# Attention B: a separate, deeper rotation for the high and low probability operands, with the matching index and wait changes on the PE, ACT and DVE

A Trainium2 kernel in raw Bass, reviewed for correctness before it was run.

## The reference

~~~python
import jax, jax.numpy as jnp
from jax import lax
import numpy as np
D_MODEL = 1024
BATCH = 1
SEQ = 2048
DEPTH = 1
CHUNK = 64
HEAD_DIM = 64
N_HEADS_A = 8
KV_A = 2
GROUP_A = N_HEADS_A // KV_A
WINDOW = 128
WINDOW_CHUNKS = WINDOW // CHUNK
N_HEADS_B = 8
Q_BLOCK = 128
WIDTH_A = N_HEADS_A * HEAD_DIM
WIDTH_B = N_HEADS_B * HEAD_DIM
MIX_WIDTH = WIDTH_A + WIDTH_B
D_FF = ((8 * D_MODEL + 3 * 256 - 1) // (3 * 256)) * 256
SPLITS = (WIDTH_A, KV_A * HEAD_DIM, KV_A * HEAD_DIM, WIDTH_B, WIDTH_B, WIDTH_B, N_HEADS_B)
IN_COLS = sum(SPLITS)
EPS = 1e-6
ATTN_SCALE = HEAD_DIM ** -0.5
NEG_INF = -1e30
kernel_name = 'hybrid_swa_sink_fox_adaln_block'
def rms_norm(x, g):
    xf = x.astype(jnp.float32)
    y = xf * lax.rsqrt(jnp.mean(xf * xf, axis=-1, keepdims=True) + EPS)
    return (y * g.astype(jnp.float32)).astype(x.dtype)
def alibi_slopes(n_heads):
    return jnp.exp2(-8.0 * (jnp.arange(n_heads, dtype=jnp.float32) + 1.0) / n_heads)
def swa_sink_attention(q, k, v, sinks, slopes):
    B, S = q.shape[0], q.shape[1]
    n_chunks = S // CHUNK
    band = WINDOW_CHUNKS * CHUNK
    qc = q.reshape(B, n_chunks, CHUNK, KV_A, GROUP_A, HEAD_DIM)
    def band_of(t):
        tc = t.reshape(B, n_chunks, CHUNK, KV_A, HEAD_DIM)
        tp = jnp.pad(tc, ((0, 0), (WINDOW_CHUNKS - 1, 0), (0, 0), (0, 0), (0, 0)))
        return jnp.concatenate([tp[:, w:w + n_chunks] for w in range(WINDOW_CHUNKS)], axis=2)
    kb, vb = band_of(k), band_of(v)
    scores = jnp.einsum('bnqkgd,bnskd->bnkgqs', qc, kb).astype(jnp.float32) * ATTN_SCALE
    qi = jnp.arange(CHUNK)[:, None]
    kj = jnp.arange(band)[None, :]
    dist = jnp.abs(qi - kj + (WINDOW_CHUNKS - 1) * CHUNK).astype(jnp.float32)
    alibi = -slopes.reshape(KV_A, GROUP_A, 1, 1) * dist
    chunk_idx = jnp.arange(n_chunks)[:, None]
    valid = (chunk_idx - (WINDOW_CHUNKS - 1) + kj // CHUNK) >= 0
    scores = jnp.where(valid[None, :, None, None, None, :], scores + alibi, NEG_INF)
    sink = sinks.astype(jnp.float32).reshape(KV_A, GROUP_A, 1, 1)
    m = jnp.maximum(scores.max(axis=-1, keepdims=True), sink)
    p = jnp.exp(scores - m)
    denom = p.sum(axis=-1, keepdims=True) + jnp.exp(sink - m)
    probs = (p / denom).astype(v.dtype)
    out = jnp.einsum('bnkgqs,bnskd->bnqkgd', probs, vb)
    return out.reshape(B, S, WIDTH_A)
def forgetting_attention(q, k, v, log_f):
    B, S = q.shape[0], q.shape[1]
    n_blocks = S // Q_BLOCK
    F = jnp.cumsum(log_f, axis=1)
    Fk = jnp.transpose(F, (0, 2, 1))
    key_pos = jnp.arange(S)
    def block(i):
        start = i * Q_BLOCK
        qb = lax.dynamic_slice_in_dim(q, start, Q_BLOCK, axis=1)
        Fq = lax.dynamic_slice_in_dim(F, start, Q_BLOCK, axis=1)
        s = jnp.einsum('bqhd,bshd->bhqs', qb, k).astype(jnp.float32) * ATTN_SCALE
        s = s + (jnp.transpose(Fq, (0, 2, 1))[..., None] - Fk[:, :, None, :])
        q_pos = start + jnp.arange(Q_BLOCK)
        s = jnp.where(key_pos[None, :] <= q_pos[:, None], s, NEG_INF)
        p = jax.nn.softmax(s, axis=-1).astype(v.dtype)
        return jnp.einsum('bhqs,bshd->bqhd', p, v)
    out = lax.map(block, jnp.arange(n_blocks))
    return jnp.transpose(out, (1, 0, 2, 3, 4)).reshape(B, S, WIDTH_B)
def setup_inputs(seed: int = 0) -> dict:
    key = jax.random.key(seed)
    ks = jax.random.split(key, 16)
    nrm = jax.random.normal
    D = D_MODEL
    return {
        'x': nrm(ks[0], (BATCH, SEQ, D), jnp.float32),
        'c': nrm(ks[1], (BATCH, D), jnp.float32),
        'w_ada': nrm(ks[2], (DEPTH, D, 6 * D), jnp.float32) * D ** -0.5,
        'b_ada': 0.02 * nrm(ks[3], (DEPTH, 6 * D), jnp.float32),
        'g_norm_mix': 1.0 + 0.02 * nrm(ks[4], (DEPTH, D), jnp.float32),
        'w_in': nrm(ks[5], (DEPTH, D, IN_COLS), jnp.float32) * D ** -0.5,
        'b_forget': jax.random.uniform(ks[6], (DEPTH, N_HEADS_B), jnp.float32, 1.0, 4.0),
        'sinks': 0.5 * nrm(ks[7], (DEPTH, N_HEADS_A), jnp.float32),
        'g_grp_a': 1.0 + 0.02 * nrm(ks[8], (DEPTH, WIDTH_A), jnp.float32),
        'g_grp_b': 1.0 + 0.02 * nrm(ks[9], (DEPTH, WIDTH_B), jnp.float32),
        'w_out': nrm(ks[10], (DEPTH, MIX_WIDTH, D), jnp.float32) * MIX_WIDTH ** -0.5,
        'g_norm_ffn': 1.0 + 0.02 * nrm(ks[11], (DEPTH, D), jnp.float32),
        'w_gate_up': nrm(ks[12], (DEPTH, D, 2 * D_FF), jnp.float32) * D ** -0.5,
        'w_down': nrm(ks[13], (DEPTH, D_FF, D), jnp.float32) * D_FF ** -0.5,
        'g_final': 1.0 + 0.02 * nrm(ks[14], (D,), jnp.float32),
    }
def reference(x, c, w_ada, b_ada, g_norm_mix, w_in, b_forget, sinks, g_grp_a, g_grp_b,
              w_out, g_norm_ffn, w_gate_up, w_down, g_final):
    B, S, D = x.shape
    slopes = alibi_slopes(N_HEADS_A)
    split_idx = list(np.cumsum(SPLITS)[:-1])
    c_act = jax.nn.silu(c)
    for l in range(DEPTH):
        mod = c_act @ w_ada[l] + b_ada[l]
        shift_a, scale_a, gate_a, shift_f, scale_f, gate_f = [m[:, None, :] for m in jnp.split(mod, 6, axis=-1)]
        h = rms_norm(x, g_norm_mix[l]) * (1.0 + scale_a) + shift_a
        proj = h @ w_in[l]
        qa, ka, va, qb, kb, vb, f_logit = jnp.split(proj, split_idx, axis=-1)
        qa = qa.reshape(B, S, N_HEADS_A, HEAD_DIM)
        ka = ka.reshape(B, S, KV_A, HEAD_DIM)
        va = va.reshape(B, S, KV_A, HEAD_DIM)
        qb = qb.reshape(B, S, N_HEADS_B, HEAD_DIM)
        kb = kb.reshape(B, S, N_HEADS_B, HEAD_DIM)
        vb = vb.reshape(B, S, N_HEADS_B, HEAD_DIM)
        log_f = jax.nn.log_sigmoid(f_logit.astype(jnp.float32) + b_forget[l].astype(jnp.float32))
        ya = swa_sink_attention(qa, ka, va, sinks[l], slopes)
        yb = forgetting_attention(qb, kb, vb, log_f)
        y = jnp.concatenate([rms_norm(ya, g_grp_a[l]), rms_norm(yb, g_grp_b[l])], axis=-1)
        x = x + gate_a * (y @ w_out[l])
        h = rms_norm(x, g_norm_ffn[l]) * (1.0 + scale_f) + shift_f
        g, u = jnp.split(h @ w_gate_up[l], 2, axis=-1)
        x = x + gate_f * ((jax.nn.silu(g) * u) @ w_down[l])
    return rms_norm(x, g_final)
_drawn_inputs = setup_inputs
def setup_inputs(seed=0):
    import zlib
    import numpy as np
    out = dict(_drawn_inputs(seed))
    spreads = {}
    factors = {'g_norm_mix': 4.794,
     'sinks': 8.0,
     'g_grp_a': 7.115,
     'g_grp_b': 7.728,
     'g_norm_ffn': 4.846,
     'g_final': 2.917}
    for name, (base, spread) in spreads.items():
        noise = np.random.default_rng([zlib.crc32(name.encode()), seed]).standard_normal(out[name].shape)
        drawn = base * np.exp(spread * noise) if base else spread * noise
        out[name] = __import__('jax').numpy.asarray(drawn.astype(out[name].dtype))
    for name, factor in factors.items():
        out[name] = (out[name] * factor).astype(out[name].dtype)
    return out
~~~

## The kernel before

This version passed the check below.

Parts that the change does not touch are left out, as marked.

~~~python
from contextlib import ExitStack
import concourse.bass as bass
from concourse import mybir
from concourse.alu_op_type import AluOpType as ALU
F32 = mybir.dt.float32
F32R = mybir.dt.float32r
ACT = mybir.ActivationFunctionType
AXX = mybir.AxisListType.X
P = 128
D = 1024
S = 2048
HD = 64
HA, KVA, HB = 8, 2, 8
GA = HA // KVA
WA, WB = HA * HD, HB * HD
DFF = 2816
EPS = 1e-6
START = 128
SCALE = HD ** -0.5
INV_SCALE = 8.0
NEG = -1e30
DT = D // P
RT = S // P
RG = 512
NRG = S // RG
TPG = RG // P
FT = DFF // P
# ... lines 28 to 30 left out
IN_COLS = FG0 + HB
PT = FG0 // P
NOW = 2
BAND = 192
V_BADA, V_GMIX, V_GFFN, V_GFIN, V_GGRP = 0, 48, 56, 64, 72
V_ROWS = 80
class Core:
# ... lines 38 to 46 left out
    def sbuf(self, name, shape, dt=F32, stack=None):
        return (stack or self.stack).enter_context(self.nc.sbuf_tensor(name, shape, dt))
    def banks(self, name, n, stack):
        return [stack.enter_context(self.nc.psum_tensor(f"{name}{i}", [P, RG], F32)) for i in range(n)]
    def sem(self, name):
        self.stage_sems.append(self.nc.alloc_semaphore(name=name))
# ... lines 53 to 70 left out
def stage_modulation(k, c, w_ada, vectors, ident_in, ones_in):
    nc = k.nc
    CH = NOW * D // RG
# ... lines 74 to 135 left out
def stage_input_norm(k, x, eps, h_hi, h_lo, stack):
    nc = k.nc
    NS = 2 * TPG
    with ExitStack() as st:
# ... lines 140 to 147 left out
        squared, rms_ready, rstd_ready, x_scaled = (k.sem("n_" + n) for n in ("squared", "rms", "rstd", "scaled"))
        tr_done, h_ready, hi_ready, lo_ready = (k.sem("n_" + n) for n in ("t", "h", "hi", "lo"))
        x_rows = x.rearrange("o (t p) d -> (o t) p d", p=P)
        start_counts(k)
        with nc.Block() as block:
# ... lines 153 to 193 left out
            def _(dve):
                with dve.Fori(0, NRG // 2) as i:
                    for r in range(2):
# ... lines 197 to 204 left out
                        for t in range(DT):
                            n = r * DT + t
                            dve.wait_ge(h_ready, START + i * 2 * DT + n + 1)
                            nc.vector.tensor_copy(h_hi[:, t, rows], h[n % 2][:, :]).then_inc(hi_ready, 1)
                            dve.wait_ge(hi_ready, START + i * 2 * DT + n + 1)
                            nc.vector.tensor_sub(h_lo[:, t, rows], h[n % 2][:, :], f32(h_hi[:, t, rows]))\
                              .then_inc(lo_ready, 1)
def split_product(nc, out, w_hi, w_lo, a_hi, a_lo, first, last):
    nc.tensor.matmul(out, w_hi, a_hi, start=first, stop=False)
    nc.tensor.matmul(out, w_hi, a_lo, start=False, stop=False)
    return nc.tensor.matmul(out, w_lo, a_hi, start=False, stop=last)
def stage_projection(k, w_in, b_forget, w_ada, h_hi, h_lo, proj, nf_dram):
    nc = k.nc
    with ExitStack() as st:
# ... lines 219 to 229 left out
        CH = (6 - NOW) * D // (2 * (PT // 2 - 1))
# ... lines 231 to 240 left out
        with nc.Block() as block:
            @block.sync
            def _(sp):
# ... lines 244 to 254 left out
                with sp.Fori(0, PT // 2 - 1) as i:
                    loads(i, True)
                loads(PT // 2 - 1, False)
            @block.tensor
            def _(pe):
# ... lines 260 to 285 left out
            def _(act):
# ... lines 287 to 300 left out
                with act.Fori(0, PT // 2) as i:
                    for s in range(2):
                        act.wait_ge(saved[s], START + i * 16)
                        for r in range(NRG):
                            act.wait_ge(done[s], START + i * NRG + r + 1)
                            nc.scalar.activation(out[s][:, r * RG:(r + 1) * RG], acc[s][r][:, :], ACT.Copy)\
                              .then_inc(copied[s], 1)
                        act.wait_ge(copied[s], START + (i + 1) * NRG)
# ... lines 309 to 330 left out
                nc.vector.tensor_scalar(logit, logit, -INV_SCALE, None, ALU.mult).then_inc(f_dve, 1)
                def multiply(i, s):
                    n = i * 2 + s
                    to = part[:, bass.ds(n * CH, CH)]
                    dve.wait_ge(a_ld[s], START + (i + 1) * 16)
                    nc.vector.tensor_scalar(to, w_a[s][:, 0, :], k.c_act[:, 0:1], None, ALU.mult).then_inc(a_used, 1)
                    for t in range(1, DT):
                        dve.wait_ge(a_used, START + n * DT + t)
                        nc.vector.scalar_tensor_tensor(to, w_a[s][:, t, :], k.c_act[:, t:t + 1], to, ALU.mult, ALU.add)\
                          .then_inc(a_used, 1)
                with dve.Fori(1, PT // 2) as i:
                    for s in range(2):
                        split(i, s)
                        multiply(i - 1, s)
                dve.wait_ge(a_col, START + 1)
                n, late = NOW * DT, (6 - NOW) * DT
                nc.vector.tensor_add(k.mod[:, n:n + late], acc[0][0][:, 0:late], k.cols[:, V_BADA + n:V_BADA + n + late])\
                  .then_inc(a_mod, 1)
                dve.wait_ge(a_mod, START + 1)
                nc.vector.scalar_tensor_tensor(k.a_ffn[:, :], k.mod[:, 4 * DT:5 * DT], 1.0, k.cols[:, V_GFFN:V_GFFN + DT],
                                               ALU.add, ALU.mult).then_inc(a_mod, 1)
def stage_attention_b(k, proj, nf_dram, mask_in, y):
    nc = k.nc
    NP = HB // 2
    units = [(hh, g) for hh in range(2) for g in (3, 2, 1, 0)]
    NU, UH = len(units), len(units) // 2
    n_tiles = [TPG * (g + 1) for _, g in units]
    K0 = [sum(n_tiles[:u]) for u in range(NU + 1)]
    NK, NT = K0[-1], NU * TPG
    SB, TB = 3, 3
    PIECES = 6
    with ExitStack() as st:
        qk_in = k.sbuf("bqk_in", [P, S], stack=st)
        v_in = k.sbuf("bv_in", [HD, S], stack=st)
        q_st = [k.sbuf(f"bq{s}", [P, S], F32R, stack=st) for s in range(2)]
        k_hi = [k.sbuf(f"bk_hi{s}", [P, S], F32R, stack=st) for s in range(2)]
        k_lo = [k.sbuf(f"bk_lo{s}", [P, S], F32R, stack=st) for s in range(2)]
        v_st = [k.sbuf(f"bv{s}", [P, RT, P], F32R, stack=st) for s in range(2)]
        nf = [k.sbuf(f"b_nf{s}", [P, S], stack=st) for s in range(2)]
        pf = [k.sbuf(f"b_pf{s}", [P, RT], stack=st) for s in range(2)]
        bias = [k.sbuf(f"b_bias{s}", [P, S], stack=st) for s in range(2)]
        mask = k.sbuf("b_mask", [P, P], stack=st)
        prob = [[k.sbuf(f"b_p{s}_{t}", [P, S], stack=st) for t in range(TPG)] for s in range(2)]
        mx = k.sbuf("b_mx", [P, TPG], stack=st)
        m8 = k.sbuf("b_m8", [P, 2], stack=st)
        neg_m = k.sbuf("b_neg_m", [P, 2], stack=st)
        den = k.sbuf("b_den", [P, 2, TPG], stack=st)
        rden = k.sbuf("b_rden", [P, TPG], stack=st)
        pt_hi = [k.sbuf(f"b_pt_hi{s}", [P, RG], F32R, stack=st) for s in range(TB)]
        pt_lo = [k.sbuf(f"b_pt_lo{s}", [P, RG], F32R, stack=st) for s in range(TB)]
        ot = k.sbuf("b_ot", [P, RG], stack=st)
        y_half = k.sbuf("b_y_half", [P, TPG, HD], stack=st)
        y_sum = k.sbuf("b_y_sum", [P, TPG, HD], stack=st)
        y_out = k.sbuf("b_y_out", [P, RT, 2 * HD], stack=st)
        sc = k.banks("b_sc", SB, st)
        tp = k.banks("b_tp", TB, st)
        oacc = k.banks("b_oacc", 1, st)[0]
        yt = k.banks("b_yt", 1, st)[0]
        vt = yt
        names = ("mask_in", "sc_done", "sc_used", "bias_row", "bias_ready", "mx", "neg_m", "exp", "tp_done",
                 "hi_ready", "lo_ready", "o_done", "ot_ready", "yt_done", "half", "ysum", "y_ready", "rden")
        (mask_ld, sc_done, sc_used, bias_row, bias_ready, mx_ready, neg_ready, exp_done, tp_done, hi_ready, lo_ready,
         o_done, ot_ready, yt_done, half_ready, sum_ready, y_ready, rden_ready) = (k.sem("b_" + n) for n in names)
        y_saved = k.sem("b_y_saved")
        passed = k.sems("b_passed", 3)
        nf_ld = k.sems("b_nf_in", 2)
        names = ("qk_in", "v_in", "qk_hi", "qk_ready", "pf", "vt_done", "v_hi", "v_lo")
        qk_ld, v_ld, qk_hi, qk_ready, pf_ready, vt_done, v_hi, v_lo = (k.sem("b_" + n) for n in names)
        def tiles_to(u):
            return K0[u + 1] if u >= 0 else K0[u + 1 + NU] - NK
        def turn(i, prepare, step, end):
            for u in range(NU):
                for m in range(n_tiles[u]):
                    step(i, u, m)
                    if u % UH == 1 and 1 <= m < 1 + PIECES:
                        hh = 1 - u // UH
                        prepare(i * 2 + (1 if hh else 2), hh, m - 1, i * NK + (0 if hh else K0[UH]),
                                i * NT + (0 if hh else UH * TPG), i + (1 if hh else 2), i * NU + (0 if hh else UH))
            end(i)
# ... lines 410 to 416 left out
        with nc.Block() as block:
# ... lines 418 to 435 left out
            def _(pool):
                pool.wait_ge(mask_ld, START + 16)
                with pool.Fori(0, NP) as i:
                    for u, (hh, g) in enumerate(units):
# ... lines 440 to 442 left out
                        for t in range(TPG):
                            n, q = u * TPG + t, g * TPG + t
                            ub, tb = (n - 2) // TPG, (n - 2) % TPG
                            c = tiles_to(ub - 1) + (tb + 1) * (units[ub][1] + 1)
                            wait_apart(pool, passed[0], sc_used, START + i * NK + c)
                            b = bias[n % 2]
                            nc.gpsimd.tensor_scalar(b[:, 0:(q + 1) * P], nf[hh][:, 0:(q + 1) * P], 1.0, pf[hh][:, q:q + 1],
# ... lines 450 to 454 left out
            def _(pe):
# ... lines 456 to 466 left out
                def scores(i, u, m):
                    hh, g = units[u]
                    t, c = m // (g + 1), m % (g + 1)
                    q, n = g * TPG + t, K0[u] + m
                    if u % UH == 0 and m == 0:
                        pe.wait_ge(qk_ready, START + i * 4 + hh * 2 + 2)
                    w = RG if c < g else (t + 1) * P
                    pe.wait_ge(sc_used, START + i * NK + (n - SB + 1 if n >= SB else 0))
                    a, b = slice(q * P, (q + 1) * P), slice(c * RG, c * RG + w)
                    nc.tensor.matmul(sc[n % SB][:, 0:w], q_st[hh][:, a], k_hi[hh][:, b], start=True, stop=False)
                    nc.tensor.matmul(sc[n % SB][:, 0:w], q_st[hh][:, a], k_lo[hh][:, b], start=False, stop=True)\
                      .then_inc(sc_done, 1)
                def transposes(i, u, j):
                    g, n = units[u][1], K0[u] + j
                    if j == 0:
                        pe.wait_ge(exp_done, START + i * NT + (u + 1) * TPG)
                    pe.wait_ge(lo_ready, START + i * NK + n - TB + 1)
                    for t in range(max(0, j - g * TPG), TPG):
                        last = nc.tensor.transpose(tp[n % TB][:, t * P:(t + 1) * P],
                                                   prob[u % 2][t][:, j * P:(j + 1) * P], k.ident[:, :])
                    last.then_inc(tp_done, 1)
                def products(i, u, j):
                    hh, g = units[u]
                    n = K0[u] + j
                    c0 = max(0, j - g * TPG) * P
                    if j == 0:
                        pe.wait_ge(ot_ready, START + i * NU + u)
                        if u % UH == 0:
                            pe.wait_ge(v_lo, START + i * 4 + hh * 2 + 2)
                    pe.wait_ge(lo_ready, START + i * NK + n + 1)
                    nc.tensor.matmul(oacc[:, c0:RG], v_st[hh][:, j, :], pt_hi[n % TB][:, c0:RG], start=(j == 0), stop=False)
                    nc.tensor.matmul(oacc[:, c0:RG], v_st[hh][:, j, :], pt_lo[n % TB][:, c0:RG],
                                     start=False, stop=(j == n_tiles[u] - 1)).then_inc(o_done, 1)
                def finish(i, u):
                    pe.wait_ge(ot_ready, START + i * NU + u + 1)
                    pe.wait_ge(sum_ready, START + i * NU + u)
                    pe.wait_ge(v_lo, START + i * 4 + (4 if u < UH else 6))
                    for t in range(TPG):
                        last = nc.tensor.transpose(yt[:, t * P:(t + 1) * P], ot[:, t * P:(t + 1) * P], k.ident[:, :])
                    last.then_inc(yt_done, 1)
                waiting = []
                def part(i, u, js):
                    for j in js:
                        transposes(i, u, j)
                        waiting.append((u, j))
                        if len(waiting) > 2:
                            products(i, *waiting.pop(0))
                    if not js and waiting:
                        products(i, *waiting.pop(0))
                def step(i, u, m):
                    if u == 0 and m == 0:
                        scores(i, u, m)
                    if m + 1 < n_tiles[u]:
                        scores(i, u, m + 1)
                    elif u + 1 < NU:
                        scores(i, u + 1, 0)
                    if m == 3 and u >= 2:
                        finish(i, u - 2)
                    part(i, u - 1, share(u, m))
                def end(i):
                    part(i, NU - 1, range(n_tiles[NU - 1]))
# ... lines 528 to 531 left out
                for piece in range(PIECES):
                    prepare(0, 0, piece, 0, 0, 1, 0)
                with pe.Fori(0, NP) as i:
                    turn(i, prepare, step, end)
            @block.scalar
            def _(act):
                def prepare(m, hh, piece, tiles, biases, loads, outputs):
                    b = piece - 2 if piece in (2, 3) else -1
                    if b < 0:
                        return
                    act.wait_ge(vt_done, START + m * 2 + b + 1)
                    act.wait_ge(o_done, START + tiles)
                    nc.scalar.activation(v_st[hh][:, b * 8:(b + 1) * 8, 0:HD],
                                         vt[:, :].rearrange("p (j d) -> p j d", d=HD), ACT.Copy).then_inc(v_hi, 1)
                def exps(i, n):
                    u, t = n // TPG, n % TPG
                    w = (units[u][1] * TPG + t + 1) * P
                    if t == 0:
                        act.wait_ge(rden_ready, START + i * NU + u - 1)
                    act.wait_ge(neg_ready, START + i * NT + n + 1)
                    nc.scalar.activation(prob[u % 2][t][:, 0:w], prob[u % 2][t][:, 0:w], ACT.Exp,
                                         bias=neg_m[:, n % 2:n % 2 + 1], scale=SCALE,
                                         accum_out=den[:, u % 2, t:t + 1]).then_inc(exp_done, 1)
                def part(i, u, js):
                    g = units[u][1]
                    for j in js:
                        n = K0[u] + j
                        c0 = max(0, j - g * TPG) * P
                        act.wait_ge(tp_done, START + i * NK + n + 1)
                        act.wait_ge(o_done, START + i * NK + n - 1)
                        nc.scalar.activation(pt_hi[n % TB][:, c0:RG], tp[n % TB][:, c0:RG], ACT.Copy).then_inc(hi_ready, 1)
                def copy_out(i, u):
                    act.wait_ge(o_done, START + i * NK + K0[u + 1])
                    act.wait_ge(yt_done, START + i * NU + u)
                    nc.scalar.activation(ot[:, :], oacc[:, :], ACT.Copy).then_inc(ot_ready, 1)
                def finish(i, u):
                    act.wait_ge(yt_done, START + i * NU + u + 1)
                    act.wait_ge(sum_ready, START + i * NU + u)
                    nc.scalar.activation(y_half[:, :, :], yt[:, :].rearrange("p (t c) -> p t c", c=P)[:, :, HD:P],
                                         ACT.Copy).then_inc(half_ready, 1)
                def step(i, u, m):
                    t, c = m // (units[u][1] + 1), m % (units[u][1] + 1)
                    if m == 2 and u >= 2:
                        copy_out(i, u - 2)
                    part(i, u - 1, share(u, m))
                    if c == 0 and (u or t):
                        exps(i, u * TPG + t - 1)
                    if m == 3 and u >= 2:
                        finish(i, u - 2)
                def end(i):
                    exps(i, NT - 1)
                    part(i, NU - 1, range(2))
                    copy_out(i, NU - 2)
                    part(i, NU - 1, range(2, n_tiles[NU - 1]))
                    finish(i, NU - 2)
                    copy_out(i, NU - 1)
                    finish(i, NU - 1)
                    act.wait_ge(y_ready, START + (i + 1) * NU)
                    act.dma_start(y[:, bass.ds(WA + i * P, P)].rearrange("(t p) c -> p t c", p=P), y_out[:, :, :])\
                       .then_inc(y_saved, 16)
# ... lines 592 to 597 left out
            def _(dve):
                def prepare(m, hh, piece, tiles, biases, loads, outputs):
# ... lines 600 to 617 left out
                    if b >= 0:
                        dve.wait_ge(v_hi, START + m * 2 + b + 1)
                        v = v_st[hh][:, b * 8:(b + 1) * 8, :]
                        nc.vector.tensor_sub(v[:, :, HD:P], vt[:, :].rearrange("p (j d) -> p j d", d=HD),
                                             f32(v[:, :, 0:HD])).then_inc(v_lo, 1)
                def logits(i, u, m):
                    g = units[u][1]
                    t, c = m // (g + 1), m % (g + 1)
                    n, x = u * TPG + t, K0[u] + m
                    if c == 0:
                        dve.wait_ge(bias_ready, START + i * NT + n + 1)
                    if m == 0:
                        dve.wait_ge(tp_done, START + i * NK + tiles_to(u - 2))
                    w = RG if c < g else (t + 1) * P
                    cols = slice(c * RG, c * RG + w)
                    wait_apart(dve, passed[1], sc_done, START + i * NK + x + 1)
                    nc.vector.tensor_tensor_reduce(out=prob[u % 2][t][:, cols], in0=sc[x % SB][:, 0:w],
                                                   in1=bias[n % 2][:, cols], scale=1.0, scalar=INV_SCALE * NEG,
                                                   op0=ALU.add, op1=ALU.max, accum_out=mx[:, c:c + 1]).then_inc(sc_used, 1)
                    if c == g:
                        dve.wait_ge(sc_used, START + i * NK + x + 1)
                        nc.vector.reduce_max(m8[:, n % 2:n % 2 + 1], mx[:, 0:g + 1], AXX).then_inc(mx_ready, 1)
                        dve.wait_ge(mx_ready, START + i * NT + n + 1)
                        dve.wait_ge(exp_done, START + i * NT + n - 1)
                        nc.vector.tensor_scalar(neg_m[:, n % 2:n % 2 + 1], m8[:, n % 2:n % 2 + 1], -SCALE, None,
                                                ALU.mult).then_inc(neg_ready, 1)
                def part(i, u, js):
                    g = units[u][1]
                    for j in js:
                        n = K0[u] + j
                        c0 = max(0, j - g * TPG) * P
                        dve.wait_ge(hi_ready, START + i * NK + n + 1)
                        nc.vector.tensor_sub(pt_lo[n % TB][:, c0:RG], tp[n % TB][:, c0:RG], f32(pt_hi[n % TB][:, c0:RG]))\
                          .then_inc(lo_ready, 1)
                def inverse(i, u):
                    dve.wait_ge(exp_done, START + i * NT + (u + 1) * TPG)
                    dve.wait_ge(y_ready, START + i * NU + u)
                    nc.vector.reciprocal(rden[:, :], den[:, u % 2, :]).then_inc(rden_ready, 1)
                def finish(i, u):
                    hh, g = units[u]
                    dve.wait_ge(half_ready, START + i * NU + u + 1)
                    nc.vector.tensor_add(y_sum[:, :, :], yt[:, :].rearrange("p (t c) -> p t c", c=P)[:, :, 0:HD],
                                         y_half[:, :, :]).then_inc(sum_ready, 1)
                    dve.wait_ge(sum_ready, START + i * NU + u + 1)
                    dve.wait_ge(rden_ready, START + i * NU + u + 1)
                    if u == 0:
                        dve.wait_ge(y_saved, START + i * 16)
                    nc.vector.tensor_tensor(y_out[:, g * TPG:(g + 1) * TPG, hh * HD:(hh + 1) * HD], y_sum[:, :, :],
                                            rden[:, :].unsqueeze(2).to_broadcast([P, TPG, HD]), ALU.mult)\
                      .then_inc(y_ready, 1)
                waiting = []
                def step(i, u, m):
                    if m == 0 and u >= 2:
                        inverse(i, u - 2)
                    logits(i, u, m)
                    js = share(u, m)
                    while waiting:
                        part(i, *waiting.pop(0))
                    part(i, u - 1, js[:-1])
                    waiting.append((u - 1, js[-1:]))
                    if m == 3 and u >= 2:
                        finish(i, u - 2)
# ... lines 680 to 691 left out
def stage_attention_a(k, proj, band_in, sinks, y):
    nc = k.nc
    NC, NL = 8, 4
    with ExitStack() as st:
# ... lines 696 to 700 left out
        v_in = k.sbuf("av_in", [HD, S], stack=st)
        v_st = k.sbuf("av", [P, RT, P], F32R, stack=st)
        band = k.sbuf("a_band", [P, GA, BAND], stack=st)
        sink = k.sbuf("a_sink", [P, GA], stack=st)
# ... lines 705 to 707 left out
        rden = k.sbuf("a_rden", [P, 4, GA], stack=st)
        pt_hi = [k.sbuf(f"a_pt_hi{s}", [P, RG], F32R, stack=st) for s in range(4)]
        pt_lo = [k.sbuf(f"a_pt_lo{s}", [P, RG], F32R, stack=st) for s in range(4)]
        ot = [k.sbuf(f"a_ot{s}", [P, RG], stack=st) for s in range(2)]
        y_half = k.sbuf("a_y_half", [P, GA, HD], stack=st)
        y_sum = k.sbuf("a_y_sum", [P, GA, HD], stack=st)
        y_out = [k.sbuf(f"a_y_out{s}", [P, GA, HD], stack=st) for s in range(2)]
        sc = [st.enter_context(nc.psum_tensor(f"a_sc{s}", [P, GA, 2 * P], F32)) for s in range(2)]
        tp = k.banks("a_tp", 2, st)
        oacc = k.banks("a_oacc", 1, st)[0]
        yt = k.banks("a_yt", 1, st)[0]
        vt = tp
        qk_ld = k.sems("a_qk_in", NL)
        v_ld, band_ld, qk_hi, qk_ready = (k.sem("a_" + n) for n in ("v_in", "band_in", "qk_hi", "qk_ready"))
        vt_done, v_hi, v_lo, zeroed = (k.sem("a_" + n) for n in ("vt_done", "v_hi", "v_lo", "zeroed"))
        names = ("sc_done", "logits", "mx", "m", "neg_m", "exp", "sink_e", "den", "rden", "tp_done",
                 "hi_ready", "lo_ready", "o_done", "ot_ready", "yt_done", "half", "ysum", "y_ready")
        (sc_done, logits, mx_ready, m_ready, neg_ready, exp_done, sink_done, den_ready, rden_ready, tp_done,
         hi_ready, lo_ready, o_done, ot_ready, yt_done, half_ready, sum_ready, y_ready) = (k.sem("a_" + n) for n in names)
        y_saved = k.sems("a_y_saved", 2)
        k_split, passed, pool_passed = k.sem("a_k_split"), k.sem("a_passed"), k.sem("a_pool_passed")
        tiles = [(j, a) for j in range(RT) for a in ((1,) if j == 0 else (0, 1))]
        T0 = [sum(1 for x, _ in tiles if x < j) for j in range(RT + 1)]
        NK = T0[-1]
# ... lines 732 to 734 left out
        with nc.Block() as block:
# ... lines 736 to 790 left out
            def _(pe):
                with pe.Fori(0, KVA) as i:
                    for b in range(2):
                        pe.wait_ge(v_ld, START + (i + 1) * 16)
                        pe.wait_ge(lo_ready, START + i * NK)
                        wait_apart(pe, passed, v_lo, START + i * 2)
                        for j in range(8):
# ... lines 798 to 800 left out
                    def scores(j):
                        pe.wait_ge(qk_ready, START + i * NC + j * NC // RT + 1)
                        pe.wait_ge(logits, START + i * RT + j - 1)
                        c0 = HD if j else P
                        keys = slice((j - 1) * P + c0, (j + 1) * P)
                        for g in range(GA):
                            q = q_st[:, g, j * P:(j + 1) * P]
                            nc.tensor.matmul(sc[j % 2][:, g, c0:], q, k_hi[:, keys], start=True, stop=False)
                            last = nc.tensor.matmul(sc[j % 2][:, g, c0:], q, k_lo[:, keys], start=False, stop=True)
                        last.then_inc(sc_done, 1)
                    def probs_t(j):
# ... lines 812 to 815 left out
                        for n, a in mine(j):
                            pe.wait_ge(lo_ready, START + i * NK + (n - 1 if n >= 2 else 0))
                            for g in range(GA):
                                last = nc.tensor.transpose(tp[n % 2][:, g * P:(g + 1) * P],
                                                           prob[j % 2][:, g, a * P:(a + 1) * P], k.ident[:, :])
                            last.then_inc(tp_done, 1)
                    def with_v(j):
                        pe.wait_ge(ot_ready, START + i * RT + j)
                        for n, a in mine(j):
                            pe.wait_ge(lo_ready, START + i * NK + n + 1)
                            v = v_st[:, j - 1 + a, :]
                            nc.tensor.matmul(oacc[:, :], v, pt_hi[n % 4][:, :], start=(n == mine(j)[0][0]), stop=False)
                            nc.tensor.matmul(oacc[:, :], v, pt_lo[n % 4][:, :], start=False, stop=(n == mine(j)[-1][0]))\
                              .then_inc(o_done, 1)
                    def out_rows(j):
                        pe.wait_ge(ot_ready, START + i * RT + j + 1)
# ... lines 832 to 846 left out
            def _(act):
                with act.Fori(0, KVA) as i:
                    for b in range(2):
                        act.wait_ge(vt_done, START + i * 2 + b + 1)
                        act.wait_ge(o_done, START + i * NK)
                        nc.scalar.activation(v_st[:, b * 8:(b + 1) * 8, 0:HD],
                                             vt[b][:, :].rearrange("p (j d) -> p j d", d=HD), ACT.Copy).then_inc(v_hi, 1)
                    def exps(j):
                        act.wait_ge(neg_ready, START + i * RT + j + 1)
                        act.wait_ge(den_ready, START + i * RT + j - 1)
                        c0 = HD if j else P
                        for g in range(GA):
                            p = prob[j % 2][:, g, c0:]
                            last = nc.scalar.activation(p, p, ACT.Exp, bias=neg_m[:, j % 2, g:g + 1],
                                                        accum_out=den[:, j % 2, g:g + 1])
                        last.then_inc(exp_done, 1)
                        nc.scalar.activation(sink_e[:, j % 2, :], sink_m[:, j % 2, :], ACT.Exp).then_inc(sink_done, 1)
                    def high_parts(j):
                        for n, _ in mine(j):
                            act.wait_ge(tp_done, START + i * NK + n + 1)
                            act.wait_ge(o_done, START + i * NK + (n - 3 if n >= 4 else 0))
                            nc.scalar.activation(pt_hi[n % 4][:, :], tp[n % 2][:, :], ACT.Copy).then_inc(hi_ready, 1)
                    def out_t(j):
                        act.wait_ge(o_done, START + i * NK + T0[j + 1])
                        act.wait_ge(yt_done, START + i * RT + j - 1)
                        nc.scalar.activation(ot[j % 2][:, :], oacc[:, :], ACT.Copy).then_inc(ot_ready, 1)
                    def half_rows(j):
                        act.wait_ge(yt_done, START + i * RT + j + 1)
                        act.wait_ge(sum_ready, START + i * RT + j)
                        nc.scalar.activation(y_half[:, :, :], yt[:, :].rearrange("p (t c) -> p t c", c=P)[:, :, HD:P],
                                             ACT.Copy).then_inc(half_ready, 1)
                    for j in range(-1, RT + 2):
                        if unit(j):
# ... lines 880 to 887 left out
            def _(dve):
                for s in range(2):
                    nc.vector.memset(prob[s][:, :, 0:HD], 0.0).then_inc(zeroed, 1)
                with dve.Fori(0, KVA) as i:
                    for b in range(2):
                        dve.wait_ge(v_hi, START + i * 2 + b + 1)
                        v = v_st[:, b * 8:(b + 1) * 8, :]
                        nc.vector.tensor_sub(v[:, :, HD:P], vt[b][:, :].rearrange("p (j d) -> p j d", d=HD),
                                             f32(v[:, :, 0:HD])).then_inc(v_lo, 1)
                    def maxima(j):
                        s = j % 2
                        c0 = HD if j else P
                        n = i * RT + j + 1
                        dve.wait_ge(sc_done, START + n)
                        if j == 0:
                            dve.wait_ge(band_ld, START + (i + 1) * 32)
                        dve.wait_ge(tp_done, START + i * NK + (T0[j - 1] if j >= 2 else 0))
                        nc.vector.scalar_tensor_tensor(prob[s][:, :, c0:], sc[s][:, :, c0:], SCALE, band[:, :, c0 - HD:],
                                                       ALU.mult, ALU.add).then_inc(logits, 1)
                        dve.wait_ge(logits, START + n)
                        nc.vector.reduce_max(mx[:, s, :], prob[s][:, :, c0:], AXX).then_inc(mx_ready, 1)
                        dve.wait_ge(mx_ready, START + n)
                        nc.vector.tensor_tensor(m[:, s, :], mx[:, s, :], sink[:, :], ALU.max).then_inc(m_ready, 1)
# ... lines 911 to 914 left out
                    def low_parts(j):
                        for n, _ in mine(j):
                            dve.wait_ge(hi_ready, START + i * NK + n + 1)
                            nc.vector.tensor_sub(pt_lo[n % 4][:, :], tp[n % 2][:, :], f32(pt_hi[n % 4][:, :]))\
                              .then_inc(lo_ready, 1)
                    def denominators(j):
# ... lines 921 to 948 left out
def stage_mix_output(k, y, x, w_out, eps, x1_t, h2_t):
    nc = k.nc
    HALF = DT // 2
    with ExitStack() as st:
# ... lines 953 to 976 left out
        S_ = {n: k.sem("m_" + n) for n in names}
# ... lines 978 to 983 left out
        TR = 4 * DT
        Y_AT, X_AT = (0, 2 * DT), (DT, 3 * DT)
        start_counts(k)
        with nc.Block() as block:
# ... lines 988 to 1006 left out
            def _(pe):
# ... lines 1008 to 1024 left out
                def sums(r, t):
                    pe.wait_ge(S_["sq_lo"], START + r * DT + t + 1)
                    if t == 0:
                        pe.wait_ge(S_["rms"], START + r)
                    nc.tensor.matmul(total[:, :], k.ones_r[:, :], sq_hi[t % 2][:, :], start=(t == 0), stop=False)
                    nc.tensor.matmul(total[:, :], k.ones_r[:, :], sq_lo[t % 2][:, :], start=False, stop=(t == DT - 1))\
                      .then_inc(S_["sum"], 1)
                pe.wait_ge(S_["w_lo"], START + DT)
# ... lines 1033 to 1059 left out
            def _(act):
# ... lines 1061 to 1074 left out
                def y_copy(i, b, t):
                    n = Y_AT[b] + t
                    act.wait_ge(S_["tr"], START + i * TR + n + 1)
                    act.wait_ge(S_["y_lo"], START + (i * 2 + b) * DT + t - 1)
                    nc.scalar.activation(y_tmp[t % 2][:, :], tr[n % 2][:, :], ACT.Copy,
                                         scale=k.cols[:, V_GGRP + t:V_GGRP + t + 1]).then_inc(S_["copied"], 1)
                def x_copy(i, b, t):
# ... lines 1082 to 1084 left out
                    act.wait_ge(S_["tr"], START + i * TR + n + 1)
                    nc.scalar.activation(xt[b][:, t, :], tr[n % 2][:, :], ACT.Copy).then_inc(S_["copied"], 1)
                def square(i, b, t):
                    r = i * 2 + b
# ... lines 1089 to 1206 left out
def stage_ffn(k, x1_t, h2_t, w_gate_up, w_down, g_final, eps, out):
    nc = k.nc
    NSLOT = 4
    DOWN = [(0, 8), (8, 8), (16, FT - 16)]
    NX = 4
    with ExitStack() as st:
# ... lines 1213 to 1231 left out
        S_ = {n: k.sem("f_" + n) for n in names}
# ... lines 1233 to 1236 left out
        N_UP, N_DN = 2 * FT, len(DOWN) * DT
        PER = (N_UP + N_DN) // NSLOT
        DN0 = N_UP // NSLOT
        start_counts(k)
        with nc.Block() as block:
# ... lines 1242 to 1295 left out
            def _(act):
# ... lines 1297 to 1301 left out
                def group(r, more):
# ... lines 1303 to 1314 left out
                    for t in range(DT):
                        act.wait_ge(S_["fin_t"], START + r * DT + t + 1)
                        nc.scalar.activation(rows[:, :, t * P:(t + 1) * P],
                                             bank[6 + t % 2][:, :].rearrange("p (q c) -> p q c", c=P), ACT.Copy)\
                          .then_inc(S_["copied"], 1)
                        if t + NX - 1 < DT:
# ... lines 1321 to 1335 left out
                with act.Fori(0, NRG - 1) as r:
                    group(r, True)
                group(NRG - 1, False)
                act.wait_ge(S_["saved"], START + NRG * 16)
            @block.vector
            def _(dve):
# ... lines 1342 to 1404 left out
                with dve.Fori(0, NRG - 1) as r:
                    group(r, True)
                group(NRG - 1, False)
def build(nc, x, c, w_ada, b_ada, g_norm_mix, w_in, b_forget, sinks, g_grp_a, g_grp_b, w_out, g_norm_ffn,
          w_gate_up, w_down, g_final, ident, ones, mask, band, out):
    proj = nc.dram_tensor("proj_t", (PT * P, S), F32, kind="Internal").ap()
    nf = nc.dram_tensor("neg_f8", (HB, S), F32, kind="Internal").ap()
    y = nc.dram_tensor("y_heads", (S, WA + WB), F32, kind="Internal").ap()
    x1 = nc.dram_tensor("x1_t", (D, S), F32, kind="Internal").ap()
    h2 = nc.dram_tensor("h2_t", (D, S), F32, kind="Internal").ap()
# ... lines 1415 to 1443 left out
_INS = ["x", "c", "w_ada", "b_ada", "g_norm_mix", "w_in", "b_forget", "sinks", "g_grp_a", "g_grp_b", "w_out",
# ... lines 1445 to 1457 left out
def kernel(**inputs):
    import numpy as np
    import concourse.bacc as bacc
    from concourse.bass_utils import run_bass_kernel_spmd as run
    nc = bacc.Bacc("TRN2", target_bir_lowering=False, num_devices=1)
    arrays, args = {}, []
    for name, a in [(n, np.ascontiguousarray(inputs[n])) for n in _INS] + list(_constants().items()):
        arrays[f"in_{name}"] = a
        args.append(nc.dram_tensor(f"in_{name}", a.shape, mybir.dt.from_np(a.dtype), kind="ExternalInput").ap())
    args.append(nc.dram_tensor("out", (1, S, D), F32, kind="ExternalOutput").ap())
# ... lines 1468 to 1471 left out
~~~

## The change

In the forgetting-attention stage, the split probability tiles `pt_hi` and `pt_lo` shared a three-deep rotation with the transpose banks `tp`. The change gives the SBUF operands their own depth, `PS = 4`, and leaves the PSUM banks at `TB = 3`. ACT's wait on `o_done` is relaxed to the product that last used the slot, so its copy of tile n no longer waits for product n-2. The aim is more slack between the transposes, the hi/lo split and the products with V.

~~~diff
--- before.py
+++ after.py
@@ -356,9 +356,9 @@
     NU, UH = len(units), len(units) // 2
     n_tiles = [TPG * (g + 1) for _, g in units]
     K0 = [sum(n_tiles[:u]) for u in range(NU + 1)]
     NK, NT = K0[-1], NU * TPG
-    SB, TB = 3, 3
+    SB, TB, PS = 3, 3, 4
     PIECES = 6
     with ExitStack() as st:
         qk_in = k.sbuf("bqk_in", [P, S], stack=st)
         v_in = k.sbuf("bv_in", [HD, S], stack=st)
@@ -375,10 +375,10 @@
         m8 = k.sbuf("b_m8", [P, 2], stack=st)
         neg_m = k.sbuf("b_neg_m", [P, 2], stack=st)
         den = k.sbuf("b_den", [P, 2, TPG], stack=st)
         rden = k.sbuf("b_rden", [P, TPG], stack=st)
-        pt_hi = [k.sbuf(f"b_pt_hi{s}", [P, RG], F32R, stack=st) for s in range(TB)]
-        pt_lo = [k.sbuf(f"b_pt_lo{s}", [P, RG], F32R, stack=st) for s in range(TB)]
+        pt_hi = [k.sbuf(f"b_pt_hi{s}", [P, RG], F32R, stack=st) for s in range(PS)]
+        pt_lo = [k.sbuf(f"b_pt_lo{s}", [P, RG], F32R, stack=st) for s in range(PS)]
         ot = k.sbuf("b_ot", [P, RG], stack=st)
         y_half = k.sbuf("b_y_half", [P, TPG, HD], stack=st)
         y_sum = k.sbuf("b_y_sum", [P, TPG, HD], stack=st)
         y_out = k.sbuf("b_y_out", [P, RT, 2 * HD], stack=st)
@@ -493,10 +493,10 @@
                         pe.wait_ge(ot_ready, START + i * NU + u)
                         if u % UH == 0:
                             pe.wait_ge(v_lo, START + i * 4 + hh * 2 + 2)
                     pe.wait_ge(lo_ready, START + i * NK + n + 1)
-                    nc.tensor.matmul(oacc[:, c0:RG], v_st[hh][:, j, :], pt_hi[n % TB][:, c0:RG], start=(j == 0), stop=False)
-                    nc.tensor.matmul(oacc[:, c0:RG], v_st[hh][:, j, :], pt_lo[n % TB][:, c0:RG],
+                    nc.tensor.matmul(oacc[:, c0:RG], v_st[hh][:, j, :], pt_hi[n % PS][:, c0:RG], start=(j == 0), stop=False)
+                    nc.tensor.matmul(oacc[:, c0:RG], v_st[hh][:, j, :], pt_lo[n % PS][:, c0:RG],
                                      start=False, stop=(j == n_tiles[u] - 1)).then_inc(o_done, 1)
                 def finish(i, u):
                     pe.wait_ge(ot_ready, START + i * NU + u + 1)
                     pe.wait_ge(sum_ready, START + i * NU + u)
@@ -557,10 +557,10 @@
                     for j in js:
                         n = K0[u] + j
                         c0 = max(0, j - g * TPG) * P
                         act.wait_ge(tp_done, START + i * NK + n + 1)
-                        act.wait_ge(o_done, START + i * NK + n - 1)
-                        nc.scalar.activation(pt_hi[n % TB][:, c0:RG], tp[n % TB][:, c0:RG], ACT.Copy).then_inc(hi_ready, 1)
+                        act.wait_ge(o_done, START + i * NK + n - PS + 1)
+                        nc.scalar.activation(pt_hi[n % PS][:, c0:RG], tp[n % TB][:, c0:RG], ACT.Copy).then_inc(hi_ready, 1)
                 def copy_out(i, u):
                     act.wait_ge(o_done, START + i * NK + K0[u + 1])
                     act.wait_ge(yt_done, START + i * NU + u)
                     nc.scalar.activation(ot[:, :], oacc[:, :], ACT.Copy).then_inc(ot_ready, 1)
@@ -646,9 +646,9 @@
                     for j in js:
                         n = K0[u] + j
                         c0 = max(0, j - g * TPG) * P
                         dve.wait_ge(hi_ready, START + i * NK + n + 1)
-                        nc.vector.tensor_sub(pt_lo[n % TB][:, c0:RG], tp[n % TB][:, c0:RG], f32(pt_hi[n % TB][:, c0:RG]))\
+                        nc.vector.tensor_sub(pt_lo[n % PS][:, c0:RG], tp[n % TB][:, c0:RG], f32(pt_hi[n % PS][:, c0:RG]))\
                           .then_inc(lo_ready, 1)
                 def inverse(i, u):
                     dve.wait_ge(exp_done, START + i * NT + (u + 1) * TPG)
                     dve.wait_ge(y_ready, START + i * NU + u)
~~~

## The check

The check is the build for the chip, then a run in the instruction-level simulator with its race detector on. The run must end, and the outputs must be finite and agree with the reference within bounds. The ways it can end:

A. it passes
B. a data race: two accesses to the same memory (SBUF, PSUM or DRAM) that nothing orders, a PSUM bank conflict among them
C. a semaphore race: a wait that different increments can meet, or an increment or clear that is not ordered with a wait and can change what the wait sees
D. deadlock or hang: instructions wait on each other for ever, whether the build finds the cycle, the simulator stops, or the run times out
E. NaN or inf turns up in an output or on the way
F. wrong values: finite, but they differ from the reference by more than the check allows
G. a read of memory that was never written or still holds another tile's data, or an access out of bounds
H. the build refuses the kernel: no space, an operand or instruction that the hardware rules do not allow, or a check of the builder such as low-precision accumulation
I. the chip stops the program with an error

## The review, before the run

**Slot reuse in `pt_hi`.** ACT writes tile n into `pt_hi[n % PS]`, last read by product n-4. It first waits `o_done >= START + i * NK + n - PS + 1`, which is n-3 products of this trip, so tiles 0 to n-4 are finished. That is exact. `o_done` is raised by the second matmul of each product, and the PE issues products in FIFO order through `waiting`. One engine increments it, so a count names one product.

**Trip boundary.** This is the place to distrust, because n restarts at 0 on each trip.
- `n_tiles` is 16, 12, 8, 4 for each of two heads, so NK = 80.
- 80 % 3 = 2, so the old rotation was misaligned: slot 0 was last used by tile 78. The old `n - 1` wait was one stricter than three slots need, and that covered it.
- 80 % 4 = 0, so the new rotation continues across trips. Tile 0 follows tile 76 and waits for `i*80 - 3`, which is tiles 0 to 76. Tile 3 follows tile 79 and waits for `i*80`. Both are exact, with no clamp needed.

**`pt_lo`.** DVE waits `hi_ready` for n+1. ACT raises that only after its own wait for product n-4, so the overwrite is ordered through ACT. The DVE read of `pt_hi` for n-4 precedes `lo_ready`, which product n-4 waits for, so ACT's rewrite is ordered after it as well.

**Reads by the products.** The PE waits `lo_ready` for n+1, and lo follows hi. All four index sites use `% PS` for the SBUF operands, with the same `c0:RG` range written and read, so no unwritten columns are read.

**`tp` banks.** They stay on `% TB` in the transposes, the ACT copy and the DVE subtract. Transpose n waits for `lo_ready` n-2, which frees tile n-3. DVE reads a bank only after ACT's `hi_ready`, so the two do not meet in one bank. At the boundary 80 % 3 matters for `tp`. The final products, which must be issued inside the loop body, wait for all 80 low parts before the next trip's transposes. This is unchanged. PSUM is 3 + 3 + 1 + 1 = 8 banks, as before.

**What else the stricter wait might have ordered.** It gave PE-before-ACT/DVE edges, and these other reuses have their own waits:
- `v_st`: `act.wait_ge(o_done, START + tiles)`.
- `oacc`: `o_done` at `K0[u + 1]`; the next unit's products wait on `ot_ready`.
- `ot`: `yt_done`.
- `prob`: `tp_done` at `tiles_to(u - 2)`.
- `den`: `rden_ready`.
- `yt`: `yt_done`, `half_ready` and `sum_ready`.

**Deadlock and counts.** The program order on every engine is unchanged, and one wait is lower. That cannot create a cycle. The lowest value is START - 3 = 125, met at once; the transposes already wait on START - 2. The number of increments is unchanged.

**SBUF space.** The extra pair of tiles costs 4 KiB per partition.
- Q, K hi, K lo, V, `nf` and `bias` take 6 × 16 KiB = 96 KiB.
- `qk_in` and `v_in` take 16, `prob` 64, `pt` now 16, `y_out` 8, `ot` 2, and `y_half` with `y_sum` 2.
- `mask` takes 0.5 KiB, and the small tensors are a few hundred bytes.

The stage total is about 204.8 KiB. The persistent `ident`, `ones_r`, `cols`, `mod`, `c_act` and `a_ffn` add roughly 1.6 KiB, giving about 206.4 KiB. The Trainium skill's SBUF page puts usable space at about 208 KiB per partition after the descriptor scratch. It fits with a little over 1 KiB to spare. The persistent allocations are partly out of view, so this deserves the least trust.

**Numerics.** The operations, dtypes and accumulation order are the same; only addresses change.

Chances: A 87%, B 3%, C 1%, D 1%, E 0.5%, F 1%, G 0.5%, H 5.5%, I 0.5%.

Forecast: A.

## The result

The version passed the check.

## Which parts matter

Each of these was run through the same check:

- the change without its part at lines 497 to 498 (from `nc.tensor.matmul(oacc[:, c0:RG], v_st[hh][:, j, :], pt_hi[n % TB][:, c`) of the kernel before: failed with a data race ("RaceCondition: Single-core race (core 0) / READ(b_pt_hi0) without proper synchronization with prior op WRITE(b_pt_hi0) which is Activation instruction #173, but this READ is only synchronized with Activation instructions through #172. / Prior Instruction I-3403 : ACT Activation wait:S[b_o_done]>=R[Activation_tmp_3348] out=[dt.float32r@b_pt_hi0_set:[[512, 128], [1, 512]]] in=[dt.float32@b_tp1_set:[[512, 128], [1, 512]], 0, 1, 0] func=ActivationFunctionType.Copy  update:S[b_hi_ready]++1")
- the change without its part at lines 561 to 562 (from `act.wait_ge(o_done, START + i * NK + n - 1)`) of the kernel before: read memory that it had not written, or went out of bounds ("RuntimeError: Attempt to read data for sbuf tensor b_pt_hi3 (id: 86) accessed memory that's potentially conflicting with /   - w_ada_late1 (line 48, ")

## Why

The change only holds if four places agree on where tile n lives: ACT's copy, DVE's subtract, and the two matmuls of a product. All four now use `% PS` for `pt_hi` and `pt_lo`. `tp` stays on `% TB`.

**The product's index (lines 497 to 498).** ACT writes tile 4 into `pt_hi[0]`. Had the product stayed on `% TB`, product 3 would read `pt_hi[0]` instead of `pt_hi[3]`. Its only wait on the operand, `pe.wait_ge(lo_ready, START + i * NK + n + 1)`, covers tiles up to 3. The `o_done` wait of tile 4's copy asks for only one finished product, and nothing else orders the copy against product 3.

The run without this part failed that way: `READ(b_pt_hi0)` is not synchronized with a copy out of `b_tp1`. A copy from `tp[1]` into `pt_hi[0]` needs n % 3 = 1 and n % 4 = 0, which tile 4 fits. The message does not name the tile.

**The copy's index and wait (lines 561 to 562).** With this part left out, ACT keeps filling slots 0 to 2, and nothing ever writes `pt_hi[3]`. DVE reads `f32(pt_hi[n % PS][:, c0:RG])` for tile 3 and finds bytes of an earlier stage. The run says so: `b_pt_hi3` "accessed memory that's potentially conflicting with" `w_ada_late1`. This part holds the index and the wait together, so the run shows that the index is needed and says nothing about the wait alone.

**The loosened wait.** `act.wait_ge(o_done, START + i * NK + n - PS + 1)` asks for n-3 products of the trip, that is tiles 0 to n-4. Tile n-4 is the last holder of slot n % 4. `o_done` rises once per product, on the second matmul, after both operands have been read.

**The trip boundary.** NK is 80 and 80 % 4 = 0, so slots carry on unbroken.
- Tile 0 of trip i reuses the slot of tile 76 and waits for `i * 80 - 3` products, which ends at tile 76.
- A depth that does not divide 80, with the same exact form of wait, would fall short here if that wait stood alone. With three slots, tile 0 reuses the slot of tile 78 but would wait only for products through tile 77 (not run). ACT's `end` closes that gap whatever the depth: `copy_out(i, NU - 1)` waits for all 80 products of the trip before the next trip's first copy.
- The old `n - 1` asked for one product more than three slots need inside a trip, and that was exactly enough at the boundary.

**`pt_lo`.** DVE's subtract has no `o_done` wait of its own. It waits `hi_ready` for n+1, and ACT raises that only after its wait for product n-4. If DVE's subtract did not follow ACT's copy, this ordering would be gone.

**`tp` banks.** Inside a trip, `pe.wait_ge(lo_ready, START + i * NK + n - TB + 1)` frees tile n-3 before transpose n, so ACT running further ahead still works on another bank than DVE. Across trips 80 % 3 = 2, and that wait alone would leave tile 78 uncovered. The next trip's first transpose also waits on `exp_done`, which ACT raises only after `copy_out(i, NU - 1)` has waited for all 80 products, and each product waited for its own low part; that closes the gap. The change touches neither.

**Not settled.** No run isolates the loosened wait, the allocation part or DVE's part. The build shows that the two extra tiles, one high and one low, fit, but not by how much. No timing is shown, so it is unknown whether the fourth slot saves anything.

## On a chip

Nothing shown ran on a chip, so whether the extra slack shortens the stage is open. The Trainium skill's PSUM page says that two engines on one bank and quadrant at the same time raise a hardware error. By the code's waits the `tp` banks stay apart, and the race detector's pass agrees, but no device run shows it.

## The review in hindsight

The forecast was right. The steps that carry it are the slot-reuse count inside a trip and the check of the index sites. The count across the loop boundary is right too: "80 % 4 = 0, so the new rotation continues across trips", with tile 0 waiting for products through tile 76 and tile 3 for `i*80`. ACT's copy did not depend on it, because `copy_out(i, NU - 1)` at the end of each trip already waits for all 80 products; the review names that wait for `oacc` but does not apply it to the slots.

The check that "all four index sites use `% PS`" named the sites that matter. The two runs with a part left out confirm it for the product and for ACT's copy.

The review's largest remaining chance, 5.5% for a refused build, rested on a space count of about 206.4 KiB against roughly 208. Its persistent part was estimated from lines left out, and the review said so. The pass shows that it fits but does not confirm the figure.

## What to carry to other kernels

When one buffer of a shared rotation gets its own depth, list every site that indexes it and see that writer and readers all moved. Here one product left behind gave a data race, and one writer left behind gave a read of a slot that nothing had filled.
Then check the reuse wait across the loop boundary as well as inside a trip. If the tile count per trip is not a multiple of the depth, a wait that is exact inside the trip can fall short at its start, so look for another wait that covers the boundary, as `copy_out`'s wait for all products does here.
